# A change to a kernel

A Trainium2 kernel in raw Bass. Each change is traced through the code before it is run; then its result is given, and at the end why.

## The inputs

From the reference program:

~~~python
D_MODEL = 1024
BATCH = 1
SEQ = 1024
DEPTH = 1
N_META = 16
GRID_W = 64
HEAD_DIM = 64
N_Q_HEADS = 8
N_KV_HEADS = 2
GQA_GROUP = N_Q_HEADS // N_KV_HEADS
ATTN_WIDTH = N_Q_HEADS * HEAD_DIM
KV_WIDTH = N_KV_HEADS * HEAD_DIM
FOURIER_GROUPS = 8
FOURIER_GROUP_DIM = 64
FOURIER_WIDTH = FOURIER_GROUPS * FOURIER_GROUP_DIM
MIX_WIDTH = FOURIER_WIDTH + ATTN_WIDTH
IN_WIDTH = 2 * FOURIER_WIDTH + ATTN_WIDTH + 2 * KV_WIDTH + ATTN_WIDTH
SPLIT_POINTS = (FOURIER_WIDTH, 2 * FOURIER_WIDTH, 2 * FOURIER_WIDTH + ATTN_WIDTH,
                2 * FOURIER_WIDTH + ATTN_WIDTH + KV_WIDTH,
                2 * FOURIER_WIDTH + ATTN_WIDTH + 2 * KV_WIDTH)
Q_BLOCK = 128
ROPE_THETA = 10000.0
AXIS_ROT_DIM = HEAD_DIM // 2
AXIS_N_FREQ = AXIS_ROT_DIM // 2
EPS = 1e-6
ATT_HEADS = 8
ATT_WIDTH = ATT_HEADS * HEAD_DIM
CONV_GROUPS = 8
CONV_WIDTH = D_MODEL - ATT_WIDTH
CONV_K = 3
FFN_CONV_K = 3
D_FF = 2816
RMS_EPS = 1e-6
_drawn_inputs = setup_inputs
def setup_inputs(seed=0):
    out = dict(first_inputs(seed))
    for name, value in second_inputs(seed + 1).items():
        if name != "x":
            out[name + "_2"] = value
    return out
def setup_inputs(seed=0):
    import zlib
    import numpy as np
    out = dict(_drawn_inputs(seed))
    spreads = {}
    factors = {'b_fmix': 4.271, 'q_norm_g': 8.0, 'k_norm_g': 8.0}
    for name, (base, spread) in spreads.items():
        noise = np.random.default_rng([zlib.crc32(name.encode()), seed]).standard_normal(out[name].shape)
        drawn = base * np.exp(spread * noise) if base else spread * noise
        out[name] = __import__('jax').numpy.asarray(drawn.astype(out[name].dtype))
    for name, factor in factors.items():
        out[name] = (out[name] * factor).astype(out[name].dtype)
    return out
~~~

## The kernel

This version passes the check below. Parts that the changes do not touch are left out, as marked.

~~~python
from contextlib import ExitStack
import concourse.bass as bass
import numpy as np
from concourse import mybir
F32 = mybir.dt.float32
F32R = mybir.dt.float32r
ALU = mybir.AluOpType
ACT = mybir.ActivationFunctionType
AX = mybir.AxisListType.X
P = 128
D = 1024
KT = D // P
N_TOK = 1024
TT = N_TOK // P
# ... lines 15 to 17 left out
DH = 64
HEADS = 8
KV_HEADS = 2
GROUP = HEADS // KV_HEADS
FW = 512
# ... lines 23 to 26 left out
HALF = FOLD // 2
# ... lines 28 to 33 left out
FT = FF // P
PAIR = 2 * P
PAIRS = HEADS * TT // 2
NEG = -2.0 ** 100
LAG = 3
VROWS = FT * 2 + 4 + 4
EXP_AND_LN = 6
# ... lines 41 to 50 stand in the diff
C_KV = C_FGATE + 4
C_Q = C_KV + 2
C_AGATE = C_Q + 4
C_OUT = C_AGATE + 4
C_V2 = C_OUT + 8
C_MIX = C_V2 + 4
C_BR = C_MIX + 8 + len(BESIDE)
C_OUT2 = C_BR + KT
# ... lines 59 to 67 left out
T_OUT2 = T_V2 + TT
U_FGATE = 0
U_AGATE = 4
U_UP = 8
N_U = 0
N_A1 = N_U + KTILES
N_A2 = N_A1 + KTILES
# ... lines 75 to 80 stand in the diff
        out += BESIDE[n:n + size]
# ... lines 82 to 107 stand in the diff
    groups = [(2 * NF, C_FIN + 4)]
    for h in range(2):
        groups += [(4, C_DFT + 2 * h + 1), (4, C_DFT + 2 * h + 2), (8, None)]
    groups += [(KTILES, C_KV + 2), (TT, C_Q + 4), (TT, C_OUT + 4), (TT, C_OUT + 8), (TT, C_V2 + 4),
               (TT, C_OUT2 + 4), (TT, C_OUT2 + 8)]
    out, count = [], 0
# ... lines 114 to 136 left out
def two_block_kernel(nc, a, const, scratch, out):
    ctx = ExitStack()
    with ctx:
        S = {name: ctx.enter_context(nc.semaphore(name)) for name in SEMS}
        TM = tm_signals()
        base = (nc.sbuf_base + 63) // 64 * 64
        def at(name, shape, first, dt=F32):
            size = int(np.prod(shape[1:]))
            assert first + size <= TOP, (name, first + size, TOP)
            return nc.alloc_sbuf_tensor_at(name, shape, dt, offset=base + 4 * first)
# ... lines 147 to 151 left out
        VEC = at("vectors", [P, 3, VROWS], c0 + 128)
# ... lines 153 to 171 left out
        for block_uses, first in (((N_U, N_A1), R2 + 10240), ((N_A2, N_A4), R2 + 8192)):
# ... lines 173 to 182 left out
        FC = at("f_in", [P, 2, 2, NF, FW], R2, F32R)
        DE = at("dft", [P, 2, 2, 4, HALF], R1, F32R)
        TAILR = at("dft_tail_raw", [P, 4, HALF], R2 + 10240)
        TAIL = at("dft_tail", [P, 2, 4, HALF], R2 + 11280, F32R)
# ... lines 187 to 220 left out
        B = R1 + 16384
        QS2 = [at(f"q2_stack{i}", [P, N_TOK], B + 1024 * i, F32R) for i in range(2)]
        KHH2 = [at(f"k2_hi_hi{i}", [P, N_TOK], B + 2048 + 1024 * i, F32R) for i in range(2)]
        KLL2 = [at(f"k2_lo_lo{i}", [P, N_TOK], B + 4096 + 1024 * i, F32R) for i in range(2)]
        ZL = at("softplus_part", [P, 2, N_TOK], B + 6144)
        ZS = at("softplus", [P, 3, N_TOK], B + 8192)
        WT = at("stick_w_t", [P, 2, TT, 2 * P], B + 11264, F32R)
        VH = at("v2_split", [P, 2, TT, P], B + 15360, F32R)
        VR = at("v2", [P, TT, FW], B + 17408)
        AT = at("att_out", [P, 2, PAIR], B + 21504)
        GT = at("gate_out", [P, 2, FW], B + 22016)
        PROD = at("cc_cx", [P, N_TOK + 2], c1)
# ... lines 233 to 243 stand in the diff
        GP = at("post_gain", [P, D], R2 + 13312)
        JUNK2 = at("junk2", [P, D], R2 + 14336)
        XRR = at("x1_again", [P, 2, D], R2 + 15360)
        UB = at("up_buf", [P, 2, N_TOK], c1)
        A4 = at("ffn_in", [P, 2, KT, N_TOK], R1, F32R)
        FFT = at("ffn_mid", [P, FT, N_TOK], TOP - FT * N_TOK)
        FS = at("ffn_split", [P, 2, 2, N_TOK], R1, F32R)[:, :, :, 0:FW]
# ... lines 251 to 254 left out
        PB = ctx.enter_context(nc.psum_tensor("psum", [P, 8, 512], F32))
        def pair(d):
            return PB[:, 2 * d:2 * d + 2, :].rearrange("p b n -> p (b n)")
# ... lines 258 to 261 left out
        def slot(c):
            return WR[:, c % 4, 0, :], WR[:, c % 4, 1, :]
        def plain(r):
            return r.bitcast(F32)
        def tokens_of(u):
            return (META + P * u, P) if u < TT else (0, META)
# ... lines 268 to 276 stand in the diff
            if t < 3:
                eng.wait_ge(S["dn_mm"], 3 * half + t + 1)
            else:
                eng.wait_ge(S["w_used"], C_DOWN + FT * (half + 1))
        def mix_free(u, h):
            kind, f = MIX[u]
            if kind == "q":
                return "st_v", 12 * f + 2 * (h + 1)
            if kind == "k":
                return "st_v", 12 * f + 4 + 4 * (h + 1)
            if kind in ("cx", "cb"):
                return "mix_v", 4 * f + 2 * (kind == "cb") + h + 1
            if kind == "cc":
                return "mix_a", 2 * f + h + 1
            return "mix_a", 8 + 4 * f + 2 * (kind == "gc") + h + 1
        def mix_ready(eng, u, h):
            if h:
                eng.wait_ge(S["w_used"], C_MIX + u + 1)
            else:
                eng.wait_ge(S["mix_half"], u + 1)
        def mix_bank(h):
            return PB[:, 6 + h, :]
        def folded(n):
            h, i = divmod(n, NF)
            return h, h * FOLDS + P * i, (P if i < 4 else REST[h])
        scratch = dict(scratch)
        for name, shape in (("gates", (2, D, N_TOK)), ("att", (512, N_TOK)), ("conv", (512, N_TOK))):
            scratch[name] = nc.dram_tensor(f"scratch_{name}", shape, F32, kind="Internal").ap()
# ... lines 305 to 308 left out
        def small_loads(sp):
            nf = 2 * FT
            sp.wait_ge(S["vec_zero"], 1)
# ... lines 312 to 316 left out
            for g in range(8):
                r = DH * (g % 2)
                sp.dma_start(WBD[r:r + DH, g // 2, r:r + DH], a["w_fmix"][0, g]).then_inc(S["cw_in"], 16)
            sp.dma_start(ROPER[:, :, :, :], const["rope"]).then_inc(S["rope_in"], 16)
            sp.dma_start(GAINS[:, 0, :], a["q_norm_g"][0, :].partition_broadcast(P)).then_inc(S["rope_in"], 16)
            sp.dma_start(GAINS[:, 1, :], a["k_norm_g"][0, :].partition_broadcast(P)).then_inc(S["rope_in"], 16)
        @block.sync
        def _(sp):
            for t in range(1, KTILES, 2):
                sp.dma_start(XALL[0:tokens_of(t)[1], t, :], x_tile(t)).then_inc(S[f"x_in{t}"], 16)
                if t == 1:
                    sp.dma_start(IDENT[:, :], const["ident"]).then_inc(S["consts"], 16)
# ... lines 329 to 334 stand in the diff
                for first, src in parts:
                    size = int(np.prod(src.shape[1:]))
                    dst = WS[:, c % 2, first:first + size]
                    if len(src.shape) == 3:
                        dst = dst.rearrange("p (k n) -> p k n", k=src.shape[1])
                    sp.dma_start(dst, src).then_inc(S[f"w_staged{c % 2}"], 16)
            up = a["w_up_2"][0].rearrange("(k p) n -> p k n", p=P)
            with sp.Fori(0, FT) as j:
                for s in range(2):
                    sp.wait_ge(S["w_split"], j * 2 + (C_UP + s - 1))
# ... lines 345 to 354 left out
        def _(pool):
# ... lines 356 to 384 left out
        def _(pe):
# ... lines 386 to 390 left out
            def three(dst, sh, sl, mh, ml, first, last):
                pe.matmul(dst, sh, mh, start=first, stop=False)
                pe.matmul(dst, sh, ml, start=False, stop=False)
                return pe.matmul(dst, sl, mh, start=False, stop=last)
# ... lines 395 to 402 left out
            def tm_units(t0, units, c0, chunks, ncols, stat, before=None, after=None, follows=False):
                def part(u, j):
# ... lines 405 to 413 left out
                    for q in range(WCH // ncols):
                        k = j * (WCH // ncols) + q
                        sh, sl = stat(u, k)
# ... lines 417 to 433 left out
            def fm_unit(n, wait, c, mov, banks=None):
# ... lines 435 to 438 left out
                sh, sl = slot(c)
# ... lines 440 to 467 left out
            for h in range(2):
                for kind in range(2):
# ... lines 470 to 472 left out
                    for ct in range(4):
                        n = T_DFT + 16 * h + 4 * kind + ct
                        pe.wait_ge(S["tm_free"], n - 3)
                        for i in range(NF):
                            sh, sl = (FC[:, x, kind, i, P * ct:P * ct + P] for x in range(2))
# ... lines 478 to 549 left out
            def attend(p, part):
# ... lines 551 to 593 left out
            def mix(count):
                nonlocal at_unit, at_matmul
                for _ in range(count):
# ... lines 597 to 600 left out
                    if m == 0 and at_unit:
                        sem, value = mix_free(at_unit - 1, h)
                        pe.wait_ge(S[sem], value)
                    sh, sl = slot(C_MIX + at_unit)
# ... lines 605 to 612 left out
            def stick_scores(i):
                h, t = i // TT, stick_tile(i)
                n = P * (t + 1)
                if i % (2 * TT) == 0:
                    pe.wait_ge(S["st_v"], 12 * (i // (2 * TT) + 1))
                if i == 0:
                    pe.wait_ge(S["causal_set"], 2)
                if i >= 2:
                    pe.wait_ge(S["z_e"], i - 1)
                for b in range((n + FW - 1) // FW):
                    lo, hi = FW * b, min(n, FW * (b + 1))
                    q = QS2[h % 2][:, P * t:P * t + P]
                    pe.matmul(PB[:, 2 * (i % 2) + b, 0:hi - lo], q, KHH2[h % 2][:, lo:hi], start=True, stop=False)
                    pe.matmul(PB[:, 2 * (i % 2) + b, 0:hi - lo], q, KLL2[h % 2][:, lo:hi], start=False, stop=hi < n)
                ins = pe.matmul(PB[:, 2 * (i % 2) + b, hi - lo - P:hi - lo], IDR[:, :], CAUSAL[:, :],
                                start=False, stop=True)
                ins.then_inc(S["z_mm"], 1)
            def turn_weights(i, g):
                t = stick_tile(i)
                if g > t // 4:
                    return
                n = turned(i) + g
                if g == 0:
                    pe.wait_ge(S["z_w"], i + 1)
                if n:
                    pe.wait_ge(S["wt_lo"], n)
                for kt in range(4 * g, min(4 * g + 4, t + 1)):
                    ins = pe.transpose(PB[:, 4, P * (kt % 4):P * (kt % 4) + P], ZS[:, i % 3, P * kt:P * kt + P], IDENT[:, :])
                ins.then_inc(S["wt_mm"], 1)
            def stick_attend(p):
                h, c2 = p // 4, stick_tile(2 * p) // 2 * 2
                pe.wait_ge(S["wt_lo"], turned(2 * p + 2))
                if p % 8 == 0:
                    pe.wait_ge(S["vh_set"], p // 8 + 1)
                if p:
                    pe.wait_ge(S["at_out"], p)
                for kt in range(c2 + 2):
                    q0 = P if kt > c2 else 0
                    vh, vl = (VH[:, x, kt, DH * (h % 2):DH * (h % 2) + DH] for x in range(2))
# ... lines 652 to 699 stand in the diff
                    pe.wait_ge(S["mr_done"], k + 1)
                return (MR[:, x, k, P * u:P * u + P] for x in range(2))
            tm_units(T_OUT2, TT, C_OUT2, 4, FW, mr_stat)
            tm_units(T_OUT2 + TT, TT, C_OUT2 + 4, 4, FW, mr_stat, follows=True,
                     after=lambda u: transpose_tile(N_A4 + u - LAG, N_A4, N_A4) if u >= LAG else None)
            def up_half(s, h):
                for k in range(KT):
# ... lines 707 to 709 left out
                if h:
                    ins.then_inc(S["w_used"], 1)
# ... lines 712 to 733 left out
            for half in range(2):
                def down(j, s, first=False, last=False):
# ... lines 736 to 739 left out
                    for t in ((2, 3, 0, 1) if first and not half else range(4)):
# ... lines 741 to 745 left out
                        sh, sl = (FS[:, s % 2, x, P * t:P * t + P] for x in range(2))
# ... lines 747 to 760 left out
        def _(act):
            chain = [0]
            jobs = [0, 0]
            def mark(ins):
                chain[0] += 1
                ins.then_inc(S["a_chain"], 1)
                return chain[0]
            def link(ins):
                act.wait_ge(S["a_chain"], mark(ins))
# ... lines 770 to 786 left out
            def ready(n):
                name, value = TM[n]
# ... lines 789 to 830 left out
            for u in range(2 * NF):
                h, _, rows = folded(u)
# ... lines 833 to 989 left out
            for s in range(TT + LAG):
# ... lines 991 to 995 left out
                if 1 <= s <= TT:
                    t = s - 1
                    act.wait_ge(S["x1_out"], t + 1)
                    act.dma_start(scratch["x1"][P * t:P * t + P, :], H[:, t, :]).then_inc(S["x1_stored"], 16)
# ... lines 1000 to 1004 left out
            for u in range(TT):
                n = T_V2 + u
                ready(n)
                act.activation(VR[:, u, :], PB[:, tm_bank(n), :], ACT.Copy).then_inc(S["tm_free"], 1)
            act.wait_ge(S["causal_in"], 16)
            act.activation(CAUSAL[:, :], CAUSALR[:, :], ACT.Copy).then_inc(S["causal_set"], 1)
# ... lines 1011 to 1030 stand in the diff
                act.wait_ge(S["z_mm"], i + 1)
                if i >= 2:
                    act.wait_ge(S["z_e"], i - 1)
                link(act.activation(b, pair(i % 2)[:, 0:n], ACT.Abs))
                link(act.activation(b, b, ACT.Exp, scale=-1.0))
                act.activation(b, b, ACT.Ln, bias=1.0).then_inc(S["z_l"], 1)
            def weights(i):
                n = P * (stick_tile(i) + 1)
                act.wait_ge(S["z_e"], i + 1)
                act.activation(ZS[:, i % 3, 0:n], ZS[:, i % 3, 0:n], ACT.Exp).then_inc(S["z_w"], 1)
            def x1_rows(t):
                return scratch["x1"][P * t:P * t + P, :]
            def weights_hi(i, g):
                t = stick_tile(i)
                if g > t // 4:
                    return
                if i % 2 == 0 and i and g == 0:
                    act.wait_ge(S["av2_mm"], i // 2)
                n = turned(i) + g
                w = min(4, t + 1 - 4 * g)
                act.wait_ge(S["wt_mm"], n + 1)
                act.activation(WT[:, 0, 4 * g:4 * g + w, P * (t % 2):P * (t % 2) + P],
                               PB[:, 4, 0:P * w].rearrange("p (k n) -> p k n", n=P), ACT.Copy).then_inc(S["wt_hi"], 1)
            unsent = []
            def send():
                while unsent:
                    g, f, h = unsent.pop()
                    n = 4 * f + 2 * g + h
                    act.wait_ge(S["mix_a"], 8 + n + 1)
                    act.dma_start(scratch["gates"][g, P * f:P * f + P, FW * h:FW * h + FW], GT[:, n % 2, :])\
                       .then_inc(S[f"g_st{n % 2}"], 16)
# ... lines 1062 to 1068 stand in the diff
                        act.activation(PROD[:, 2 + FW * h:2 + FW * h + FW], mix_bank(h), ACT.Copy).then_inc(S["mix_a"], 1)
                    elif kind in ("ga", "gc"):
                        g = int(kind == "gc")
                        n = 4 * f + 2 * g + h
                        send()
                        mix_ready(act, u, h)
                        if n >= 2:
                            act.wait_ge(S[f"g_st{n % 2}"], 16 * (n // 2))
                        act.activation(GT[:, n % 2, :], mix_bank(h), ACT.Copy).then_inc(S["mix_a"], 1)
                        unsent.append((g, f, h))
            def store_attended(p):
                row = slice(DH * (p // 4 % 2), DH * (p // 4 % 2) + DH)
                first, col = DH * (p // 4), P * (stick_tile(2 * p) // 2 * 2)
                act.wait_ge(S["at_out"], p + 1)
                act.dma_start(scratch["att"][first:first + DH, col:col + PAIR], AT[row, p % 2, :])\
                   .then_inc(S[f"at_st{p % 2}"], 16)
            def store_conv(f):
                act.wait_ge(S["mix_v"], 4 * f + 4)
                act.dma_start(scratch["conv"][P * f:P * f + P, :], CY[:, :]).then_inc(S["cv_st"], 16)
# ... lines 1088 to 1140 stand in the diff
                if f + 1 < KT:
                    sigmoid_gates(f + 1)
                if f + 2 < KT:
                    act.wait_ge(S["mg_free"], 2 * f + 2)
                    load_gates(f + 2)
                act.wait_ge(S["mg_t"], f + 1)
                act.activation(MR[:, 0, f, :], MT[:, 0, :], ACT.Copy).then_inc(S["mr_hi"], 1)
            act.wait_ge(S["w_used"], C_OUT2)
            act.wait_ge(S["mr_done"], KT)
# ... lines 1150 to 1181 left out
            def up_steps(i, last):
                for s in range(4):
# ... lines 1184 to 1190 left out
                    act.activation(UB[:, g, :], pair((s + 2) % 4), ACT.Copy,
                                   scale=VEC[:, 2, bass.ds(i * 2 + (q + FT * g), 1)]).then_inc(S["up_c"], 1)
# ... lines 1193 to 1245 left out
        def _(v):
            chain = [0]
            jobs = [0]
            def mark(ins):
                chain[0] += 1
                ins.then_inc(S["v_chain"], 1)
                return chain[0]
            def link(ins):
                v.wait_ge(S["v_chain"], mark(ins))
# ... lines 1255 to 1262 left out
            def ready(n):
                name, value = TM[n]
# ... lines 1265 to 1327 left out
            for u in range(2 * NF):
                h, _, rows = folded(u)
# ... lines 1330 to 1413 left out
            for u in range(TT + 1):
# ... lines 1415 to 1417 left out
                if u:
                    cols = slice(P * (u - 1), P * u)
# ... lines 1420 to 1492 left out
            for s in range(TT + LAG):
# ... lines 1494 to 1498 left out
                if s >= LAG:
                    lo_of_tile(N_A2 + s - LAG, A2, P * (s - LAG))
                refine_pair(s)
# ... lines 1502 to 1543 stand in the diff
            def weights_lo(i, g):
                t = stick_tile(i)
                if i < 0 or i >= STEPS or g > t // 4:
                    return
                n = turned(i) + g
                w = min(4, t + 1 - 4 * g)
                v.wait_ge(S["wt_hi"], n + 1)
                cols = slice(P * (t % 2), P * (t % 2) + P)
                v.tensor_tensor(WT[:, 1, 4 * g:4 * g + w, cols], PB[:, 4, 0:P * w].rearrange("p (k n) -> p k n", n=P),
                                plain(WT[:, 0, 4 * g:4 * g + w, cols]), ALU.subtract).then_inc(S["wt_lo"], 1)
            def attended2(p):
                row = slice(DH * (p // 4 % 2), DH * (p // 4 % 2) + DH)
                v.wait_ge(S["av2_mm"], p + 1)
                if p >= 2:
                    v.wait_ge(S[f"at_st{p % 2}"], 16 * (p // 2))
                v.tensor_copy(AT[row, p % 2, :], PB[0:DH, 5, 0:PAIR]).then_inc(S["at_out"], 1)
            nf = 2 * FT
            def evacuate(place):
# ... lines 1562 to 1568 stand in the diff
                        v.tensor_tensor(prod, mix_bank(h), prod, ALU.mult).then_inc(S["mix_v"], 1)
                        if h:
                            v.wait_ge(S["mix_v"], 4 * f + 2)
                            if f:
                                v.wait_ge(S["cv_st"], 16 * f)
                            link(v.tensor_scalar(CY[:, :], PROD[:, 2:N_TOK + 2], VEC[:, 2, nf + f:nf + f + 1], None, ALU.mult))
                            link(v.scalar_tensor_tensor(out=CY[:, :], in0=PROD[:, 1:N_TOK + 1], scalar=VEC[:, 1, nf + f:nf + f + 1],
                                                        in1=CY[:, :], op0=ALU.mult, op1=ALU.add))
                            v.scalar_tensor_tensor(out=CY[:, :], in0=PROD[:, 0:N_TOK], scalar=VEC[:, 0, nf + f:nf + f + 1],
                                                   in1=CY[:, :], op0=ALU.mult, op1=ALU.add).then_inc(S["cv_y"], 1)
                    elif kind == "cb":
                        mix_ready(v, u, h)
                        v.wait_ge(S["cv_y"], f + 1)
# ... lines 1582 to 1623 stand in the diff
                v.tensor_tensor(MR[:, 1, f, :], MT[:, 0, :], plain(MR[:, 0, f, :]), ALU.subtract).then_inc(S["mr_done"], 1)
            v.wait_ge(S["gains2_in"], 32)
            for s in range(TT + LAG):
                refine_pair(s)
                if s < TT:
                    link(v.scalar_tensor_tensor(out=Y[:, s, :], in0=Y[:, s, :], scalar=RX[:, s:s + 1], in1=GP[:, :],
                                                op0=ALU.mult, op1=ALU.mult))
                    v.wait_ge(S[f"xr_in{s % 2}"], 16 * (s // 2 + 1))
                    v.tensor_tensor(Y[:, s, :], Y[:, s, :], XRR[:, s % 2, :], ALU.add).then_inc(S["x2_out"], 1)
# ... lines 1633 to 1708 left out
    first = {"q": 0, "k": 512, "cb": 1536, "cc": 2048, "cx": 2560, "ga": 3072, "gc": 4096}
# ... lines 1710 to 1740 left out
        for kind in range(2):
# ... lines 1742 to 1752 left out
def kernel(**inputs):
# ... lines 1754 to 1764 left out
    scratch = {name: nc.dram_tensor(f"scratch_{name}", shape, F32, kind="Internal").ap()
# ... lines 1766 to 1770 left out
~~~

## The check

Each version is built for the chip and then run in the instruction-level simulator with its race detector on. The run must end, and the outputs must be finite and agree with the reference within bounds. A version can fail by a data race, a semaphore race, a deadlock, NaN or inf, wrong values, a read of memory that it has not written, or a refusal by the build. The simulator fills memory that was never written with NaN and refuses most reads of bytes that still belong to an earlier tile. The race detector takes semaphore waits and drains, with what follows from them, as order. Queue order serves between TensorE's matmuls and transposes, except in the row-tile case below; on another engine it does not order a compute instruction's write after an earlier compute instruction's read, whatever the distance. It also counts as data races, when nothing orders them, two engines on one PSUM bank and 32-partition quadrant, reads included; two matmuls from different row tiles of one tiling mode into one bank and quadrant; and two Pool instructions in which different Q7 cores both read or both write the same 16 partitions, the cores being counted from each operand's start partition. A wait on an engine's compute instruction covers its earlier compute instructions. Most reads of SBUF or PSUM bytes last written under another tensor's name are refused, padding included.

## Change 1, to the kernel above

~~~diff
--- before.py
+++ after.py
@@ -41,10 +41,14 @@
 A_GATE_PAIRS = (2, 0, 1, 3)
 GATE1 = 1792
 STEPS = HEADS * TT
-BESIDE = [(kind, f) for f in range(4) for kind in ("cc", "cx", "cb")] + [(kind, f) for f in range(KT) for kind in ("ga", "gc")]
-SEGMENTS = (6, 7, 7, 6)
-TAIL = len(BESIDE) - sum(SEGMENTS)
+GATES = [(kind, f) for f in range(KT) for kind in ("ga", "gc")]
+CONVS = [[(kind, f) for kind in ("cc", "cx", "cb")] for f in range(4)]
+BESIDE = CONVS[0] + GATES[0:3] + CONVS[1] + GATES[3:6] + CONVS[2] + CONVS[3] + GATES[6:]
+SEGMENTS = (6, 6, 7, 9)
 UNIT = 2 * KT * 3
+HALF_UNIT = UNIT // 2
+COVER = 14
+LAST = 20
 C_FIN = 0
 C_DFT = C_FIN + 4
 C_FGATE = C_DFT + 4
@@ -75,6 +79,11 @@
 N_A4 = N_A2 + TT
 def spread(total, parts):
     return [total * (i + 1) // parts - total * i // parts for i in range(parts)]
+def stick_tile(i):
+    h, t = divmod(i, TT)
+    return TT - 1 - t if h % 2 else t
+def stick_width(i):
+    return stick_tile(i) + 1 if 0 <= i < STEPS else 0
 def mix_units():
     out, n = [("q", 0), ("k", 0)], 0
     for s, size in enumerate(SEGMENTS):
@@ -82,26 +91,38 @@
         n += size
         if s < 3:
             out += [("q", s + 1), ("k", s + 1)]
-    return out + BESIDE[n:]
+    return out
+def apportion(total, weights):
+    bounds = [round(total * sum(weights[:i]) / sum(weights)) for i in range(len(weights) + 1)]
+    return [b - a for a, b in zip(bounds, bounds[1:])]
+def beside_share(i):
+    attend = stick_width(i - 3) + stick_width(i - 2) if i % 2 else 0
+    return 16 + 2.3 * stick_width(i) + 0.3 * stick_width(i - 1) - 0.5 * stick_width(i + 2) - 0.7 * attend
 def mix_slices():
-    out = []
+    out = [[0, 0, 0] for _ in range(STEPS + 2)]
     for s, size in enumerate(SEGMENTS):
-        first, end = max(2 * TT * s - 1, 0), 2 * TT * (s + 1) - (1 if s < 3 else 0)
-        out += [spread(m, 3) for m in spread(UNIT * size, end - first)]
-    left = UNIT * TAIL
-    out += [spread(16, 3) for _ in range(3)]
-    out.append([left - 48, 0, 0])
+        first = 2 * TT * s - 1 if s else 0
+        end = 2 * TT * (s + 1) - 2 if s < 3 else STEPS + 2
+        total = UNIT * size - COVER + (HALF_UNIT if s < 3 else -LAST)
+        for i, m in zip(range(first, end), apportion(total, [beside_share(i) for i in range(first, end)])):
+            b = min(m, 8) if stick_width(i - 1) > 4 else 0
+            c = (m - b + 1) // 2 if i < end - 1 or s == 3 else 0
+            out[i] = [m - b - c, b, c]
+        if s < 3:
+            out[end - 1][2] = HALF_UNIT
+            out[end] = [UNIT, COVER, out[end][2]]
+    out[STEPS + 1][2] += LAST
     return out
 MIX = mix_units()
 SLICES = mix_slices()
+assert sum(map(sum, SLICES)) + 2 * UNIT + COVER == UNIT * len(MIX)
 def beside_done():
-    out, n, unit = {}, 0, 0
-    place = [(i, x) for i, step in enumerate(SLICES) for x, m in enumerate(step) for _ in range(m)]
+    out, n = {}, 2 * UNIT + COVER
+    place = [(-1, 2)] * n + [(i, x) for i, step in enumerate(SLICES) for x, m in enumerate(step) for _ in range(m)]
     for u, (kind, f) in enumerate(MIX):
-        if kind not in ("q", "k"):
-            for h in range(2):
-                out.setdefault(place[n + UNIT // 2 - 1], []).append((u, h))
-                n += UNIT // 2
+        for h in range(2):
+            i, x = place[UNIT * u + HALF_UNIT * (h + 1) - 1]
+            out.setdefault((i, 2) if kind == "q" else (i, x), []).append((u, h))
     return out
 DONE = beside_done()
 def tm_signals():
@@ -233,11 +254,11 @@
         CY = at("conv_y", [P, N_TOK], c1 + 1032)
         CAUSALR = at("causal_raw", [P, P], c1 + 2056)
         ONE = at("one", [P, 1], c0 + 416)
-        CTS = at("conv_split", [P, 2, 4, N_TOK], B, F32R)
-        CTR = at("conv_raw", [P, 4, N_TOK], B + 4096)
-        ATS = at("att_split", [P, 2, 4, N_TOK], B + 8192, F32R)
-        ATR = at("att_raw", [P, 4, N_TOK], B + 12288)
-        GLD = at("merge_gates", [P, 2, 2, N_TOK], B + 17408)
+        CTR = at("conv_raw", [P, 4, N_TOK], B)
+        CTC = (at("conv_hi", [P, 4, N_TOK], B + 4096, F32R), at("conv_lo", [P, 4, N_TOK], B, F32R))
+        ATR = at("att_raw", [P, 4, N_TOK], B + 17408)
+        ATC = (at("att_hi", [P, 4, N_TOK], B + 8192, F32R), at("att_lo", [P, 4, N_TOK], B + 17408, F32R))
+        GLD = at("merge_gates", [P, 2, 2, N_TOK], B + 12288)
         MT = at("merged", [P, 2, N_TOK], c1)
         MR = at("merged_split", [P, 2, KT, N_TOK], R1, F32R)
         Y = at("mix_out", [P, TT, D], R2)
@@ -268,9 +289,6 @@
         def pair_place(p):
             r = DH * (p // 4 % 2)
             return slice(r, r + DH), slice(PAIR * (p % 4), PAIR * (p % 4) + PAIR), p % 4
-        def stick_tile(i):
-            h, t = divmod(i, TT)
-            return TT - 1 - t if h % 2 else t
         def turned(i):
             return sum(stick_tile(x) // 4 + 1 for x in range(i))
         def down_ready(eng, half, t):
@@ -329,6 +347,18 @@
             for c in range(C_UP):
                 if c == 2:
                     small_loads(sp)
+                if c == C_BR:
+                    sp.wait_ge(S["vh_set"], 4)
+                    sp.wait_ge(S["vh_hi"], 4)
+                    for b in range(2):
+                        sp.wait_ge(S[f"at_st{b}"], 16 * (PAIRS // 4 * 3 // 2))
+                    for f in range(3):
+                        sp.dma_start(ATR[:, f, :], scratch["att"][P * f:P * f + P, :]).then_inc(S["as_in"], 16)
+                if c == C_BR + 1:
+                    sp.wait_ge(S["z_mm"], STEPS)
+                    sp.wait_ge(S["cv_st"], 64)
+                    for f in range(4):
+                        sp.dma_start(CTR[:, f, :], scratch["conv"][P * f:P * f + P, :]).then_inc(S["ct_in"], 16)
                 if c >= 2:
                     sp.wait_ge(S["w_split"], c - 1)
                 width, parts = w_dram[c]
@@ -652,48 +682,48 @@
                     wh, wl = (WT[:, x, kt, q0:PAIR] for x in range(2))
                     ins = three(PB[0:DH, 5, q0:PAIR], vh, vl, wh, wl, kt == 0, kt == c2 + 1)
                 ins.then_inc(S["av2_mm"], 1)
-            mix(2 * UNIT)
+            mix(2 * UNIT + COVER)
             stick_scores(0)
+            stick_scores(1)
             for i, (first, second, third) in enumerate(SLICES):
-                if i + 1 < STEPS and (i + 1) % (2 * TT) == 0:
-                    mix(2 * UNIT + first)
-                    stick_scores(i + 1)
+                if i >= 3 and i % 2:
+                    stick_attend((i - 3) // 2)
+                mix(first)
+                if 1 <= i <= STEPS:
+                    turn_weights(i - 1, 0)
+                mix(second)
+                if 1 <= i <= STEPS:
+                    turn_weights(i - 1, 1)
+                if i + 2 < STEPS:
+                    stick_scores(i + 2)
+                mix(third)
+            def branch(f, br):
+                m, ready, first, bank = ((CTC, "ct_done", 4, f % 2), (ATC, "as_done", 0, 2 + f % 2))[br]
+                if not br:
+                    pe.wait_ge(S["w_split"], C_BR + f + 1)
+                if f >= 2:
+                    pe.wait_ge(S["mg_free"], 2 * (f - 2) + 1 + br)
+                elif br and f == 0:
+                    pe.wait_ge(S["at_out"], PAIRS)
+                    pe.wait_ge(S["wt_lo"], turned(STEPS))
+                elif br:
+                    pe.wait_ge(S["mix_a"], 8 + 4 * KT)
                 else:
-                    if i + 1 < STEPS:
-                        stick_scores(i + 1)
-                    mix(first)
-                if i >= 4 and i % 2 == 0:
-                    stick_attend((i - 4) // 2)
-                if 2 <= i < STEPS + 2:
-                    turn_weights(i - 2, 0)
-                mix(second)
-                if 2 <= i < STEPS + 2:
-                    turn_weights(i - 2, 1)
-                mix(third)
+                    pe.wait_ge(S["z_e"], STEPS)
+                sh, sl = slot(C_BR + f)
+                for h in range(2):
+                    for k in range(4):
+                        if f == 0 and h == 0:
+                            pe.wait_ge(S[ready], k + 1)
+                        q = first + k
+                        ins = three(PB[:, 2 * bank + h, :], sh[:, P * q:P * q + P], sl[:, P * q:P * q + P],
+                                    m[0][:, k, FW * h:FW * (h + 1)], m[1][:, k, FW * h:FW * (h + 1)], k == 0, k == 3)
+                ins.then_inc(S["w_used" if br else "br_mm"], 1)
+            branch(0, 0)
             for f in range(KT):
-                c = C_BR + f
-                pe.wait_ge(S["w_split"], c + 1)
-                sh, sl = slot(c)
-                for br, (m, ready, first) in enumerate(((CTS, "ct_done", 4), (ATS, "as_done", 0))):
-                    v = 2 * f + br
-                    if v == 0:
-                        pe.wait_ge(S["at_out"], PAIRS)
-                        pe.wait_ge(S["wt_lo"], turned(STEPS))
-                    elif v == 1:
-                        pe.wait_ge(S["mix_a"], 8 + 4 * KT)
-                    elif v == 2:
-                        pe.wait_ge(S["z_e"], STEPS)
-                    elif v >= 4:
-                        pe.wait_ge(S["mg_free"], v - 3)
-                    for h in range(2):
-                        for k in range(4):
-                            if f == 0 and h == 0:
-                                pe.wait_ge(S[ready], k + 1)
-                            q = first + k
-                            ins = three(PB[:, 2 * ((v + 2) % 4) + h, :], sh[:, P * q:P * q + P],
-                                        sl[:, P * q:P * q + P], m[:, 0, k, FW * h:FW * (h + 1)],
-                                        m[:, 1, k, FW * h:FW * (h + 1)], k == 0, k == 3)
-                    ins.then_inc(S["w_used" if br else "br_mm"], 1)
+                if f + 1 < KT:
+                    branch(f + 1, 0)
+                branch(f, 1)
             pe.wait_ge(S["mg_free"], 2 * KT - 2)
             def mr_stat(u, k):
                 if u == 0:
@@ -1011,20 +1041,23 @@
             act.activation(IDR[:, :], IDENT[:, :], ACT.Copy).then_inc(S["causal_set"], 1)
             act.wait_ge(S["x1_stored"], 16 * TT)
             act.wait_ge(S["nt_free"], N_A4)
-            def stacks(pair_of_heads):
-                for u in (MIX.index(("q", pair_of_heads)), MIX.index(("k", pair_of_heads))):
-                    for h in range(2):
-                        cols = slice(FW * h, FW * h + FW)
-                        mix_ready(act, u, h)
-                        for x in range(2):
-                            r = DH * x
-                            if MIX[u][0] == "q":
-                                act.activation(QS2[x][r:r + DH, cols], mix_bank(h)[r:r + DH, :], ACT.Copy,
-                                               scale=DH ** -0.5).then_inc(S["st_a"], 1)
-                            else:
-                                for q in (r, DH - r):
-                                    act.activation(KHH2[x][q:q + DH, cols], mix_bank(h)[r:r + DH, :],
-                                                   ACT.Copy).then_inc(S["st_a"], 1)
+            def stack_hi(u, h):
+                kind, cols = MIX[u][0], slice(FW * h, FW * h + FW)
+                mix_ready(act, u, h)
+                for x in range(2):
+                    r = DH * x
+                    if kind == "q":
+                        act.activation(QS2[x][r:r + DH, cols], mix_bank(h)[r:r + DH, :], ACT.Copy,
+                                       scale=DH ** -0.5).then_inc(S["st_a"], 1)
+                    else:
+                        for q in (r, DH - r):
+                            act.activation(KHH2[x][q:q + DH, cols], mix_bank(h)[r:r + DH, :],
+                                           ACT.Copy).then_inc(S["st_a"], 1)
+            def values_hi(pair_of_heads):
+                if pair_of_heads:
+                    act.wait_ge(S["av2_mm"], 8 * pair_of_heads)
+                cols = slice(P * pair_of_heads, P * pair_of_heads + P)
+                act.activation(VH[:, 0, :, :], VR[:, :, cols], ACT.Copy).then_inc(S["vh_hi"], 1)
             def soft_part(i):
                 n = P * (stick_tile(i) + 1)
                 b = ZL[:, i % 2, 0:n]
@@ -1062,7 +1095,9 @@
             def evacuate(place):
                 for u, h in DONE.get(place, ()):
                     kind, f = MIX[u]
-                    if kind == "cc":
+                    if kind in ("q", "k"):
+                        stack_hi(u, h)
+                    elif kind == "cc":
                         if f and h == 0:
                             act.wait_ge(S["cv_y"], f)
                         mix_ready(act, u, h)
@@ -1088,53 +1123,58 @@
             def load_gates(f):
                 for g in range(2):
                     act.dma_start(GLD[:, f % 2, g, :], scratch["gates"][g, P * f:P * f + P, :]).then_inc(S[f"gl_in{f % 2}"], 16)
+            def sigmoid_gates(f):
+                act.wait_ge(S[f"gl_in{f % 2}"], 32 * (f // 2 + 1))
+                act.activation(GLD[:, f % 2, :, :], GLD[:, f % 2, :, :], ACT.Sigmoid).then_inc(S["gl_sig"], 1)
+            def split_hi(raw, hi, f, loaded, value, done):
+                act.wait_ge(S[loaded], value)
+                act.activation(hi[:, f, :], raw[:, f, :], ACT.Copy).then_inc(S[done], 1)
             conv_ends = [max(place for place, of in DONE.items() if (MIX.index(("cb", f)), 1) in of)[0] for f in range(4)]
-            stacks(0)
-            for i in range(STEPS + 3):
+            act.wait_ge(S["tm_free"], T_OUT2)
+            values_hi(0)
+            for h in range(2):
+                stack_hi(0, h)
+            for h in range(2):
+                stack_hi(1, h)
+            soft_part(0)
+            soft_part(1)
+            for i in range(STEPS + 1):
+                send()
+                evacuate((i, 0))
+                if i:
+                    weights_hi(i - 1, 0)
                 if i < STEPS:
-                    soft_part(i)
-                send()
-                if 1 <= i <= STEPS:
-                    weights(i - 1)
-                evacuate((i - 1, 2))
-                if i >= 6 and i % 2 == 0:
-                    store_attended((i - 6) // 2)
-                if i < STEPS - 1 and (i + 1) % (2 * TT) == 0:
-                    stacks((i + 1) // (2 * TT))
-                if 2 <= i < STEPS + 2:
-                    weights_hi(i - 2, 0)
-                    weights_hi(i - 2, 1)
-                evacuate((i, 0))
+                    weights(i)
                 evacuate((i, 1))
+                if i:
+                    weights_hi(i - 1, 1)
+                if i + 2 < STEPS:
+                    soft_part(i + 2)
+                if i > 3 and i % 2 == 0:
+                    store_attended((i - 4) // 2)
+                evacuate((i, 2))
+                if i > 1 and i % (2 * TT) == 1:
+                    values_hi(i // (2 * TT))
                 for f in range(4):
                     if i == conv_ends[f] + 1:
                         store_conv(f)
-                if i == STEPS:
-                    act.wait_ge(S["z_mm"], STEPS)
-                    act.wait_ge(S["cv_st"], 64)
-                    for f in range(4):
-                        act.dma_start(CTR[:, f, :], scratch["conv"][P * f:P * f + P, :]).then_inc(S["ct_in"], 16)
-                    act.wait_ge(S["vh_set"], 4)
-                    load_gates(0)
-                    load_gates(1)
-            evacuate((STEPS + 2, 2))
             for f in range(4):
-                act.wait_ge(S["ct_in"], 64)
-                act.activation(CTS[:, 0, f, :], CTR[:, f, :], ACT.Copy).then_inc(S["ct_hi"], 1)
+                split_hi(CTR, CTC[0], f, "ct_in", 64, "ct_hi")
             store_attended(PAIRS - 1)
-            evacuate((STEPS + 3, 0))
+            evacuate((STEPS + 1, 0))
+            evacuate((STEPS + 1, 2))
             send()
+            for f in range(3):
+                split_hi(ATR, ATC[0], f, "as_in", 48, "as_hi")
             for b in range(2):
                 act.wait_ge(S[f"at_st{b}"], 8 * PAIRS)
-            for f in range(4):
-                act.dma_start(ATR[:, f, :], scratch["att"][P * f:P * f + P, :]).then_inc(S["as_in"], 16)
-            def sigmoid_gates(f):
-                act.wait_ge(S[f"gl_in{f % 2}"], 32 * (f // 2 + 1))
-                act.activation(GLD[:, f % 2, :, :], GLD[:, f % 2, :, :], ACT.Sigmoid).then_inc(S["gl_sig"], 1)
+            act.dma_start(ATR[:, 3, :], scratch["att"][P * 3:P * 4, :]).then_inc(S["as_in"], 16)
+            for b in range(2):
+                act.wait_ge(S[f"g_st{b}"], 64)
+            load_gates(0)
+            load_gates(1)
+            split_hi(ATR, ATC[0], 3, "as_in", 64, "as_hi")
             sigmoid_gates(0)
-            for f in range(4):
-                act.wait_ge(S["as_in"], 64)
-                act.activation(ATS[:, 0, f, :], ATR[:, f, :], ACT.Copy).then_inc(S["as_hi"], 1)
             for b in range(2):
                 act.wait_ge(S[f"g_st{b}"], 16 * 2 * KT)
             for f in range(KT):
@@ -1502,42 +1542,31 @@
                 if s < TT:
                     v.scalar_tensor_tensor(out=H[:, s, :], in0=H[:, s, :], scalar=RX[:, s:s + 1], in1=GF[:, :],
                                            op0=ALU.mult, op1=ALU.mult).then_inc(S["x1_out"], 1)
-            def values(pair_of_heads):
-                if pair_of_heads:
-                    v.wait_ge(S["av2_mm"], 8 * pair_of_heads)
-                else:
-                    v.wait_ge(S["tm_free"], T_OUT2)
+            def values_lo(pair_of_heads):
                 cols = slice(P * pair_of_heads, P * pair_of_heads + P)
-                v.tensor_copy(VH[:, 0, :, :], VR[:, :, cols]).then_inc(S["vh_hi"], 1)
                 v.wait_ge(S["vh_hi"], pair_of_heads + 1)
                 v.tensor_tensor(VH[:, 1, :, :], VR[:, :, cols], plain(VH[:, 0, :, :]), ALU.subtract).then_inc(S["vh_set"], 1)
-            def stacks_lo(pair_of_heads):
-                for u in (MIX.index(("q", pair_of_heads)), MIX.index(("k", pair_of_heads))):
-                    for h in range(2):
-                        cols = slice(FW * h, FW * h + FW)
-                        if MIX[u][0] == "q":
-                            v.wait_ge(S["st_a"], 12 * pair_of_heads + 2 * (h + 1))
-                        else:
-                            v.wait_ge(S["st_a"], 12 * pair_of_heads + 4 + 4 * (h + 1))
-                        for x in range(2):
-                            r = DH * x
-                            if MIX[u][0] == "q":
-                                v.scalar_tensor_tensor(out=QS2[x][DH - r:P - r, cols], in0=mix_bank(h)[r:r + DH, :],
-                                                       scalar=DH ** -0.5, in1=plain(QS2[x][r:r + DH, cols]),
-                                                       op0=ALU.mult, op1=ALU.subtract).then_inc(S["st_v"], 1)
-                            else:
-                                for q in (r, DH - r):
-                                    v.tensor_tensor(KLL2[x][q:q + DH, cols], mix_bank(h)[r:r + DH, :],
-                                                    plain(KHH2[x][r:r + DH, cols]), ALU.subtract).then_inc(S["st_v"], 1)
-            def exponent(i, between):
+            def stack_lo(u, h):
+                kind, n = MIX[u]
+                cols = slice(FW * h, FW * h + FW)
+                v.wait_ge(S["st_a"], 12 * n + (2 * (h + 1) if kind == "q" else 4 + 4 * (h + 1)))
+                for x in range(2):
+                    r = DH * x
+                    if kind == "q":
+                        v.scalar_tensor_tensor(out=QS2[x][DH - r:P - r, cols], in0=mix_bank(h)[r:r + DH, :],
+                                               scalar=DH ** -0.5, in1=plain(QS2[x][r:r + DH, cols]),
+                                               op0=ALU.mult, op1=ALU.subtract).then_inc(S["st_v"], 1)
+                    else:
+                        for q in (r, DH - r):
+                            v.tensor_tensor(KLL2[x][q:q + DH, cols], mix_bank(h)[r:r + DH, :],
+                                            plain(KHH2[x][r:r + DH, cols]), ALU.subtract).then_inc(S["st_v"], 1)
+            def exponent(i):
                 n = P * (stick_tile(i) + 1)
                 z, l, s = pair(i % 2)[:, 0:n], ZL[:, i % 2, 0:n], ZS[:, i % 3, 0:n]
                 v.wait_ge(S["z_l"], i + 1)
                 if i >= 3:
                     v.wait_ge(S["wt_mm"], turned(i - 2))
-                count = mark(v.scalar_tensor_tensor(out=s, in0=z, scalar=0.0, in1=l, op0=ALU.max, op1=ALU.add))
-                between()
-                v.wait_ge(S["v_chain"], count)
+                link(v.scalar_tensor_tensor(out=s, in0=z, scalar=0.0, in1=l, op0=ALU.max, op1=ALU.add))
                 link(v.tensor_tensor_scan(ZL[:, i % 2, n - 1::-1], ONE[:, 0:1].broadcast_to([P, n]),
                                           ZS[:, i % 3, n - 1::-1], 0.0, ALU.mult, ALU.add))
                 v.tensor_tensor(s, z, l, ALU.subtract).then_inc(S["z_e"], 1)
@@ -1562,7 +1591,9 @@
                 for u, h in DONE.get(place, ()):
                     kind, f = MIX[u]
                     cols = slice(FW * h, FW * h + FW)
-                    if kind == "cx":
+                    if kind in ("q", "k"):
+                        stack_lo(u, h)
+                    elif kind == "cx":
                         mix_ready(v, u, h)
                         v.wait_ge(S["mix_a"], 2 * f + h + 1)
                         prod = PROD[:, 2 + FW * h:2 + FW * h + FW]
@@ -1582,42 +1613,42 @@
                         v.tensor_tensor(CY[:, cols], mix_bank(h), CY[:, cols], ALU.mult).then_inc(S["mix_v"], 1)
             v.memset(ONE[:, :], 1.0).then_inc(S["ones_set"], 1)
             v.memset(PROD[:, 0:2], 0.0).then_inc(S["cv_pad"], 1)
-            values(0)
-            stacks_lo(0)
+            values_lo(0)
+            for h in range(2):
+                stack_lo(0, h)
+            for h in range(2):
+                stack_lo(1, h)
             v.wait_ge(S["ones_set"], 1)
             v.wait_ge(S["cv_pad"], 1)
-            for i in range(STEPS + 3):
-                evacuate((i - 1, 2))
-                edge = i < STEPS - 1 and (i + 1) % (2 * TT) == 0
+            for i in range(STEPS + 1):
                 if i < STEPS:
-                    exponent(i, lambda: None if edge else weights_lo(i - 2, 0))
-                else:
-                    weights_lo(i - 2, 0)
-                if edge:
-                    stacks_lo((i + 1) // (2 * TT))
-                    weights_lo(i - 2, 0)
-                weights_lo(i - 2, 1)
-                if i >= 5 and i % 2:
-                    attended2((i - 5) // 2)
-                if i > 3 and i % (2 * TT) == 3 and i < STEPS:
-                    values(i // (2 * TT))
+                    exponent(i)
+                if i:
+                    weights_lo(i - 1, 0)
                 evacuate((i, 0))
                 evacuate((i, 1))
+                if i:
+                    weights_lo(i - 1, 1)
+                if i >= 3 and i % 2:
+                    attended2((i - 3) // 2)
+                evacuate((i, 2))
+                if i > 1 and i % (2 * TT) == 1:
+                    values_lo(i // (2 * TT))
+            attended2(PAIRS - 1)
             for f in range(4):
                 v.wait_ge(S["ct_hi"], f + 1)
-                v.tensor_tensor(CTS[:, 1, f, :], CTR[:, f, :], plain(CTS[:, 0, f, :]), ALU.subtract).then_inc(S["ct_done"], 1)
-            attended2(PAIRS - 1)
+                v.tensor_tensor(CTC[1][:, f, :], CTR[:, f, :], plain(CTC[0][:, f, :]), ALU.subtract).then_inc(S["ct_done"], 1)
             for f in range(4):
                 v.wait_ge(S["as_hi"], f + 1)
-                v.tensor_tensor(ATS[:, 1, f, :], ATR[:, f, :], plain(ATS[:, 0, f, :]), ALU.subtract).then_inc(S["as_done"], 1)
+                v.tensor_tensor(ATC[1][:, f, :], ATR[:, f, :], plain(ATC[0][:, f, :]), ALU.subtract).then_inc(S["as_done"], 1)
             for f in range(KT):
                 v.wait_ge(S["gl_sig"], f + 1)
                 v.wait_ge(S["br_mm"], f + 1)
-                v.tensor_tensor(MT[:, 1, :], pair((2 * f + 2) % 4), GLD[:, f % 2, 1, :], ALU.mult).then_inc(S["mg_free"], 1)
+                v.tensor_tensor(MT[:, 1, :], pair(f % 2), GLD[:, f % 2, 1, :], ALU.mult).then_inc(S["mg_free"], 1)
                 v.wait_ge(S["w_used"], C_BR + f + 1)
                 if f:
                     v.wait_ge(S["mr_done"], f)
-                v.tensor_tensor(MT[:, 0, :], pair((2 * f + 3) % 4), GLD[:, f % 2, 0, :], ALU.mult).then_inc(S["mg_free"], 1)
+                v.tensor_tensor(MT[:, 0, :], pair(2 + f % 2), GLD[:, f % 2, 0, :], ALU.mult).then_inc(S["mg_free"], 1)
                 v.wait_ge(S["mg_free"], 2 * f + 2)
                 v.tensor_tensor(MT[:, 0, :], MT[:, 0, :], MT[:, 1, :], ALU.add).then_inc(S["mg_t"], 1)
                 v.wait_ge(S["mr_hi"], f + 1)
~~~

### Trace

1. Hunks in order.
- Constants: `BESIDE` reordered, `SEGMENTS` (6, 6, 7, 9), `HALF_UNIT`, `COVER`, `LAST`.
- `stick_tile` moved; `mix_units`, `mix_slices`, `beside_done` rewritten.
- SBUF: CTR/CTC, ATR/ATC and GLD move inside the B area.
- Sync queue: conv and att reloads placed before chunks C_BR and C_BR+1.
- PE: scores two steps ahead, new loop order, `branch(f, br)` with new PSUM pairs.
- ACT: `stack_hi`, `values_hi`, new loop, new tail. Vector: `stack_lo`, `values_lo`, `exponent` without `between`, new loop, merge reads `pair(f % 2)` and `pair(2 + f % 2)`.

2. Slice counts. UNIT = 48. BESIDE has 12+16 = 28 entries and SEGMENTS sums to 28, so MIX has 36. Segment 0 starts at 2·48+14; slices 0..13 add 6·48−14+24, reaching six units past the first two, plus 24. Then `out[end - 1][2] = HALF_UNIT` finishes q1 at (13, 2), and `out[14] = [48, 14, ..]` finishes k1 at (14, 0). Segment 3 runs to i = 65, with 20 added there. The assert on the sum agrees.

3. Are QS2/KHH2 overwritten early? Scores(15) are issued in PE iteration 13. ACT runs `evacuate((13, 2))` after `soft_part(15)`, which waited `z_mm` 16. The key `(i, 2) if kind == "q"` closes this. For k1, (14, 0) comes later still.

4. Does iteration 14 deadlock? PE runs `mix(48)`, needing q1 evacuated at (13, 2); then turn(13, 0); then `mix(14)`, needing `st_v` from k1. Vector reaches k1 after `weights_lo(13, 0)`, which needs ACT's `weights_hi(13, 0)` and so the turn PE has already issued. Scores(16) wait `st_v` 24, given in the same Vector `evacuate((14, 0))`. The chain moves.

5. Steady trip. Scores(i+2) wait `z_e` i+1, from exponent(i). turn(i−1) waits `z_w` i, from ACT iteration i−1. `stick_attend((i-3)//2)` waits turned(i−1), all turned by iteration i−1. `values_hi(1)` at i = 17 waits `av2_mm` 8, from attend(7) at the start of PE iteration 17; attend(8) at 19 waits `vh_set` 2. The last attend, 31, is at i = 65, matched by `attended2(PAIRS - 1)`. Place (65, 1) is empty because stick_width(64) = 0. Cyclic waiting is not found here.

6. Moved buffers, in floats from B. CTR 0..4096 covers QS2 and KHH2; sync waits `z_mm` 64. conv_hi 4096..8192 covers KLL2 and ZL; ACT has `z_mm` through `ct_in` and `z_e` 64 from `weights(63)`. att_hi rows 0..2, 8192..11264, are exactly ZS, whose last transposes ACT awaited through `wt_mm`. Row 3 and GLD (12288..16384) cover WT and VH; ACT has waited `at_out` 32. ATR 17408..21504 is exactly VR, and sync waits `vh_set` and `vh_hi` 4. The low parts are written in place over the raw row under a new name, and every raw row is read before its own overwrite.

7. DMA counts. Rows 0..2 of att are heads 0..5, 24 pairs, 12 per parity, so 192 = 16·(32//4·3//2). `attended2(24)` waits `at_st0` 192 before the next store, so no later increment fills the count. `as_in` is 48 before ACT issues row 3. Gates 0 and 1 need n = 0..7, four per parity, 64. The new sync waits precede only C_BR chunks, after all MIX weights, so MIX is not starved. `cv_st` 64 comes from conv 3, which sits in segment 2.

8. PSUM on entering the branches. branch(0,0) and (1,0) use banks 0..3 after `z_e` 64. branch(0,1) uses banks 4, 5 after `at_out` 32 and the last `wt_lo`. branch(1,1) uses banks 6, 7 after `mix_a` 40 = 8+32. For f ≥ 2 the value 2(f−2)+1+br is the read of the same pair two tiles earlier. These close.

9. PSUM on leaving the branches. `pe.wait_ge(S["mg_free"], 2 * KT - 2)` is unchanged: 14. Before the change, visits 14 and 15 used pairs 0 and 1, so 14 meant that pairs 2 and 3 (banks 4..7) were read. Now 14 means f = 6 is finished: pairs 0 and 2. Still unread are f = 7's pair 1 (banks 2, 3) and pair 3 (banks 6, 7).

10. Which bank does T_OUT2 open on? `tm_bank` is left out. In the old version unit 0 starts after only this wait and `mr_done` 1, as far as printed, so its bank must have been in 4..7. The value 14 rather than 13 is needed just when it lies in pair 3. The groups give T_OUT2 = 10+32+9+8+8+8+8 = 83 (NF = 5 from FC's 10240 floats), and `tm_free` waits of n−3 suggest a four-bank ring. On 4 + n % 4 that is bank 7. The exact map remains an inference.

11. Can another wait save unit 0? `mr_stat` waits `mr_done` k+1 only as k is reached; k = 0 asks for 1, long met. A `tm_free` value near 80 was also met earlier. Its weights need only an old WR slot. So PE finishes `branch(7, 1)`, passes 14, and writes `start=True` into the ring's bank. Vector's `tensor_tensor(MT[:, 0, :], pair(2 + f % 2), ...)` for f = 7 begins only after `w_used` C_BR+8, raised by the last branch matmul. Nothing printed orders it before the new matmul. The Trainium skill's PSUM page calls a TensorE write and a Vector read of one bank and quadrant at once a collision, whatever the columns. The first matmul would also replace values not yet read.

12. Could unit 0 lie on bank 4 or 5? Then it would carry PE through all eight k, if units run outermost, to `mr_done` 8, and later units would be safe. That case remains open because the loop order and bank map are unseen, but step 10 points to pair 3.

13. MT at c1 overlies PROD and CY: Vector's `ct_hi` wait implies `ct_in` and so `cv_st` 64. No fault.

14. Weighing. The attention loop, SBUF reuse and DMA counts hold. The stale threshold 14, combined with the new pair assignment, leaves banks 6 and 7 unprotected when the output projection begins. The forecast is a data race on PSUM between the first T_OUT2 matmul and the last merge read; the hidden bank map is the main doubt.

Verdict before the run: it fails with a data race (chance of passing: 24 in 100).

### Result

The version deadlocked.

~~~text
DeadlockException: Deadlock detected!
simulate(): machine quiescent with 44 timeline(s) still parked — deadlock:
  core 0 I-12152: parked on SemWait { wait: SyncWait { sync_type: semaphore, id: 203, ant_name: Some("mix_a"), wait_mode: sem_ge_imm, wait_value: Some(9), wait_reg: None }, receive_overhead_ns: 4 }
  core 0 I-15351: parked on SemWait { wait: SyncWait { sync_type: semaphore, id: 194, ant_name: Some("wt_hi"), wait_mode: sem_ge_imm, wait_value: Some(11), wait_reg: None }, receive_overhead_ns: 7 }
  core 0 I-268: parked on SemWait { wait: SyncWait { sync_type: semaphore, id: 113, ant_name: Some("w_split"), wait_mode: sem_ge_imm, wait_value: Some(45), wait_reg: None }, receive_overhead_ns: 0 }
  core 0 I-544: parked on SemWait { wait: SyncWait { sync_type: semaphore, id: 114, ant_name: Some("w_used"), wait_mode: sem_ge_reg, wait_value: None, wait_reg: Some("Pool_tmp_541") }, receive_overhead_ns: 35 }
  core 0 I-5879: parked on SemWait { wait: SyncWait { sync_type: semaphore, id: 203, ant_name: Some("mix_a"), wait_mode: sem_ge_imm, wait_value: Some(9), wait_reg: None }, receive_overhead_ns: 29 }
[cut]
~~~

## Why change 1 failed

Another version passed the same check. Against the failing version (the hunks that bear on the fault; 2 others are left out):

~~~diff
--- before.py
+++ after.py
@@ -304,14 +304,17 @@
                 return "st_v", 12 * f + 4 + 4 * (h + 1)
             if kind in ("cx", "cb"):
                 return "mix_v", 4 * f + 2 * (kind == "cb") + h + 1
-            if kind == "cc":
-                return "mix_a", 2 * f + h + 1
-            return "mix_a", 8 + 4 * f + 2 * (kind == "gc") + h + 1
+            return "mix_a", copied(u, h)
+        def copied(u, h):
+            return 2 * sum(kind in ("cc", "ga", "gc") for kind, f in MIX[:u]) + h + 1
         def mix_ready(eng, u, h):
             if h:
                 eng.wait_ge(S["w_used"], C_MIX + u + 1)
             else:
                 eng.wait_ge(S["mix_half"], u + 1)
+        def branch_pair(f, br):
+            turn = min(2 * f + 2, 2 * KT - 1) if br else max(2 * f - 1, 0)
+            return (0, 1, 3, 2)[turn % 4]
         def mix_bank(h):
             return PB[:, 6 + h, :]
         def folded(n):
@@ -1089,7 +1097,7 @@
                 while unsent:
                     g, f, h = unsent.pop()
                     n = 4 * f + 2 * g + h
-                    act.wait_ge(S["mix_a"], 8 + n + 1)
+                    act.wait_ge(S["mix_a"], copied(MIX.index((("ga", "gc")[g], f)), h))
                     act.dma_start(scratch["gates"][g, P * f:P * f + P, FW * h:FW * h + FW], GT[:, n % 2, :])\
                        .then_inc(S[f"g_st{n % 2}"], 16)
             def evacuate(place):
@@ -1595,7 +1603,7 @@
                         stack_lo(u, h)
                     elif kind == "cx":
                         mix_ready(v, u, h)
-                        v.wait_ge(S["mix_a"], 2 * f + h + 1)
+                        v.wait_ge(S["mix_a"], copied(u - 1, h))
                         prod = PROD[:, 2 + FW * h:2 + FW * h + FW]
                         v.tensor_tensor(prod, mix_bank(h), prod, ALU.mult).then_inc(S["mix_v"], 1)
                         if h:
~~~

The change interleaves gates with convolutions, but the `mix_a` thresholds still assume that all eight "cc" copies come first. The new `BESIDE` starts cc0, cx0, cb0, ga0, gc0, ga1 and only then cc1.

Two cc0 copies and the first half of ga0 bring `mix_a` to 3. ACT's `send()` then waits `8 + n + 1` with n = 0, which is 9. On PE, starting gc0's first half needs `mix_free` of ga0, `8 + 4 * f + ... + h + 1`, also 9. These are likely the two instructions parked at `mix_a` 9. ACT stops before `weights_hi(7, 0)`. Vector's `weights_lo(7, 0)` has n = turned(7) = 10 and waits `wt_hi` 11, as the message shows. The `w_split` and `w_used` waits likely follow from stopped PE.

The repair's `copied(u, h)` counts the ACT copies before u in `MIX`. `mix_free` and `send()` take their values from it, which cures the hang. The Vector wait for "cx" had the opposite error: `2 * f + h + 1` gives 3 for f = 1, while cc1's first half is increment 9, so it would pass early; `copied(u - 1, h)` mends that too (not run alone).

The rule is in the code: a counting wait needs its value in actual increment order. A chip would hang too, since no other increment can arrive.

The trace in hindsight. Step 5 went wrong: "Cyclic waiting is not found here" covered scores, turns and attends, but never `send()` or `mix_free`. Step 2 counted matmuls per slice, and steps 3 and 4 followed only the q1 and k1 waits. Step 4's "The chain moves" is false as well: ACT and PE stop on `mix_a` 9 well before iteration 14. Of the `mix_a` values, step 8 checked only the total, "`mix_a` 40 = 8+32". The total survives reordering; the intermediate values do not. Laying the printed `BESIDE` beside `act.wait_ge(S["mix_a"], 8 + n + 1)` gives 9 wanted against 3 reached. The `mix_free` values were printed as well.

Steps 9 to 12 named a second fault that execution never reached, so it was not run. With the merge on pair 3 for f = 7, `mg_free` 14 does leave banks 6 and 7 unread; whether T_OUT2 opens there rests on an inferred bank map. The passing version avoids that case: `branch_pair(7, 1)` is pair 2 and `branch_pair(6, 1)` is pair 3, whose read is covered by 14. This agrees with the suspicion but does not prove it. Step 14's "The attention loop ... hold" is false.

To carry over. When a change reorders work whose completions share one counting semaphore, list the increments in the new order and recompute every intermediate wait value, in each engine that waits, not just the final total.
